# Adaptive-norm block with recurrent, Fourier and gated mixing, then squared-ReLU feed-forward

A Trainium2 kernel in Tile, and a series of changes to it. Each change is traced through the code, then its result is given.

The kernel keeps activations transposed in `HL` as float32r high and low halves, and `mm3` forms each product from three matmuls. Python generators started by `spawn` emit norm and residual work between matmuls whenever `pump` finds them due on a matmul-time clock. Most of the feed-forward runs as seven-product blocks: `FF1` multiplies combined weights with `hT`, `FF2` multiplies combined weights with combined activations, and the sorted list `ev` interleaves their loads, preparations and steps. Pool tags "t", "h", "r" and "y" supply rotating SBUF slots and tag "b" the eight PSUM banks. Dependencies on tiles order the engines, while `behind` and `hlsplit` add explicit issue-order edges.

## The inputs

The reference program's inputs, by name, type and shape:

~~~text
x: float32 [1, 1024, 1024]
c: float32 [1, 1024]
w_ada: float32 [1, 1024, 6144]
b_ada: float32 [1, 6144]
g_pre_mix: float32 [1, 1024]
g_post_mix: float32 [1, 1024]
w_in: float32 [1, 1024, 1792]
gm_ln_g: float32 [1, 256]
gm_ln_b: float32 [1, 256]
gm_w_s: float32 [1, 4, 128, 128]
gm_b_s: float32 [1, 4, 128]
rg_conv_w: float32 [1, 4, 512]
rg_conv_b: float32 [1, 512]
rg_w_a: float32 [1, 2, 8, 64, 64]
rg_b_a: float32 [1, 2, 8, 64]
rg_w_x: float32 [1, 2, 8, 64, 64]
rg_b_x: float32 [1, 2, 8, 64]
rg_lam: float32 [1, 2, 8, 64]
ft_w: float32 [1, 4, 64, 64]
ft_b: float32 [1, 4, 64]
g_mix_out: float32 [1, 1024]
w_out: float32 [1, 1024, 1024]
g_pre_ff: float32 [1, 1024]
g_post_ff: float32 [1, 1024]
w_ff1: float32 [1, 1024, 4096]
w_ff2: float32 [1, 4096, 1024]
~~~

## The kernel

This version passes the check below. Parts that the changes do not touch are left out, as marked.

~~~python
from contextlib import nullcontext
import concourse.bass as bass
import concourse.tile as tile
from concourse import mybir
from concourse._compat import with_exitstack
F32 = mybir.dt.float32
F32R = mybir.dt.float32r
AF = mybir.ActivationFunctionType
ALU = mybir.AluOpType
PSUM = bass.MemoryType.PSUM
MUL, ADD, SUB = ALU.mult, ALU.add, ALU.subtract
D = 1024
S = 1024
DFF = 4096
NK = 8
EPS = 1e-6
HALF = ((0, 512), (512, 1024))
PV = {}
_n = 0
for _name, _w in (("b_ada", 48), ("g_pre_mix", 8), ("g_post_mix", 8), ("g_pre_ff", 8), ("g_post_ff", 8),
                  ("g_mix_out", 8), ("conv_w", 16), ("conv_b", 4), ("b_a", 8), ("b_x", 8), ("lam", 8),
                  ("ft_b", 2), ("ln_g", 2), ("ln_b", 2)):
    PV[_name] = (_n, _w)
    _n += _w
NPV = _n
@with_exitstack
def trunk(ctx, tc, xT, c, pv, ident, w_ada, w_k, w_in, w_v, gates, k1, k2, k3, gmft, w_out, w_ff1, w_ff2, out):
    nc = tc.nc
    const = ctx.enter_context(tc.tile_pool(name="const", bufs=1))
    pool = ctx.enter_context(tc.tile_pool(name="pool", bufs=19))
    psum = ctx.enter_context(tc.tile_pool(name="psum", bufs=8, space=PSUM))
    dram = ctx.enter_context(tc.tile_pool(name="dram", bufs=1, space=bass.MemoryType.DRAM))
    V, A, G, T = nc.vector, nc.scalar, nc.gpsimd, nc.tensor
    def tt(name, dt=F32, n=1024):
        return pool.tile([128, n], dt, tag="t", name=name)
    def th(name, dt=F32, n=512):
        return pool.tile([128, n], dt, tag="h", name=name, bufs=9)
    def pb(name="pb"):
        return psum.tile([128, 512], F32, tag="b", name=name)
    def pa(name="pa"):
        return [pb(name), pb(name)]
    def act2(out, ps, func, **kw):
        for h, (a, b) in enumerate(HALF):
            A.activation(out=out[:, a:b], in_=ps[h], func=func, **kw)
    def ctile(name, n, dt=F32, bufs=1):
        return const.tile([128, n], dt, name=name, tag=name, bufs=bufs)
    pvt = ctile("pvt", NPV)
    idt = ctile("idt", 128)
    ones = ctile("ones", 128)
    eps = ctile("eps", 1)
    mod = ctile("mod", 48)
    ab = ctile("ab", 56)
    sp = ctile("sp", 64)
    HL = const.tile([128, 8, 2, 1024], F32R, name="HL", tag="HL")
    big = const.tile([128, 8, 1024], F32, name="big", tag="big")
    x1d = dram.tile([8, 128, 1024], F32, name="x1d", tag="x1d")
    a1, b1, a2, b2, g1, g2, bp1 = (ab[:, i * 8:i * 8 + 8] for i in range(7))
    def col(name, i, n=1):
        a = PV[name][0] + i
        return pvt[:, a:a + n]
    clock = [0.0]
    tasks = []
    busy = [False]
    class Task:
        def __init__(self, gen, delay):
            self.gen, self.at, self.done = gen, clock[0] + delay, False
            tasks.append(self)
        def step(self):
            busy[0] = True
            try:
                self.at = clock[0] + (next(self.gen) or 0.0)
            except StopIteration:
                self.done = True
                tasks.remove(self)
            busy[0] = False
    def spawn(gen, delay=0.0):
        return Task(gen, delay)
    def pump():
        if busy[0]:
            return
        n = 0
        while n < 64:
            due = [t for t in tasks if t.at <= clock[0]]
            if not due:
                return
            min(due, key=lambda t: t.at).step()
            n += 1
    def join(*ts):
        for t in ts:
            while not t.done:
                t.step()
    pe = [None]
    def behind():
        return tc.issue_after(pe[0]) if pe[0] is not None else nullcontext()
    def mm(o, w, x, start, stop, more=False):
        pe[0] = T.matmul(o, w, x, start=start, stop=stop, skip_group_check=more).ins
        n = 1
        for d in o.shape[1:]:
            n *= d
        clock[0] += n / 2400.0 * (4 if w.dtype == F32 else 1)
    def mm3(outs, wh, wl, xs, start, stop, more=False):
        n = len(outs)
        for i in range(n):
            mm(outs[i], wh, xs[i][0], start, False, more)
        for i in range(n):
            mm(outs[i], wh, xs[i][1], False, False, more)
        for i in range(n):
            mm(outs[i], wl, xs[i][0], False, stop, more)
        pump()
    def load(src, n=1024, name="raw", tag="r"):
        r = pool.tile([128, n], F32, tag=tag, name=name, bufs={"r": 4}.get(tag))
        nc.sync.dma_start(out=r, in_=src)
        return r
    def split(src, n=1024, hi=None, lo=None, eng=None):
        hi = tt("hi", F32R, n) if hi is None else hi
        lo = tt("lo", F32R, n) if lo is None else lo
        A.copy(hi, src)
        (eng or V).tensor_tensor(out=lo, in0=src, in1=hi, op=SUB)
        return hi, lo
    wlist = []
    for m in (0, 1, 4, 5):
        wlist.append((("in", m), w_in[m], G))
    for i in range(2):
        wlist.append((("v", i), w_v[i], G))
    for m in (6, 7):
        wlist.append((("in", m), w_in[m], G))
    KO = (6, 7, 0, 1, 2, 3, 4, 5)
    for k in KO:
        wlist.append((("out", k), w_out[k], G))
    for f in range(4):
        wlist.append((("1", f), w_ff1[f], V))
    for b in (0, 1):
        for f in (2 * b, 2 * b + 1):
            wlist.append((("2", f), w_ff2[f], V))
    for f in (30, 31):
        wlist.append((("2", f), w_ff2[f], V))
    windex = {key: i for i, (key, _, _) in enumerate(wlist)}
    wtile, wpos = {}, [0]
    def prep_to(i):
        while wpos[0] <= min(i, len(wlist) - 1):
            key, src, eng = wlist[wpos[0]]
            wtile[key] = split(load(src, tag="r"), eng=eng)
            wpos[0] += 1
    def want(key, ahead=2):
        prep_to(windex[key] + ahead)
        return wtile[key]
    def hx(k, a, b):
        return HL[:, k, 0, a:b], HL[:, k, 1, a:b]
    def rstd(ss, n, dst, w=512):
        c = w // 128
        with behind():
            for i in range(c):
                mm(dst[:, i:i + 1], ss[:, i * 128:(i + 1) * 128], ones[:, 0:1], True, True)
        sd = ctile("sd", 8, bufs=4)
        dg = ctile("dg", 512)
        A.activation(out=sd[:, 0:c], in_=dst[:, 0:c], func=AF.Sqrt, scale=1.0 / n, bias=eps)
        V.reciprocal(sd[:, 4:4 + c], sd[:, 0:c])
        V.tensor_tensor(out=dg[:, 0:w].rearrange("p (i j) -> p i j", i=c),
                        in0=idt.unsqueeze(1).to_broadcast([128, c, 128]),
                        in1=sd[:, 4:4 + c].unsqueeze(2).to_broadcast([128, c, 128]), op=MUL)
        yield 2.6
        with behind():
            mm(dst[:, 0:w], ones, dg[:, 0:w], True, True)
    def run(gen):
        for _ in gen:
            pass
    nc.sync.dma_start(out=pvt, in_=pv)
    cond = tt("cond")
    nc.sync.dma_start(out=cond, in_=c)
    G.memset(ones, 1.0)
    G.memset(eps, EPS)
    def load_x(hh, m):
        a, b = HALF[hh]
        nc.sync.dma_start(out=big[:, m:m + 2, a:b], in_=xT[m:m + 2, :, a:b].rearrange("m p s -> p m s"))
    for m in range(0, 8, 2):
        load_x(0, m)
        if m == 0:
            nc.sync.dma_start(out=idt, in_=ident)
    sg = tt("sg")
    A.activation(out=sg, in_=cond, func=AF.Tanh, scale=0.5)
    V.tensor_scalar(out=sg, in0=sg, scalar1=1.0, scalar2=0.5, op0=ADD, op1=MUL)
    V.tensor_tensor(out=cond, in0=cond, in1=sg, op=MUL)
    def xsum(hh, m, ss, eng):
        a, b = HALF[hh]
        for k in (m, m + 1):
            if k == 0:
                A.activation(out=ss, in_=big[:, k, a:b], func=AF.Square)
                continue
            sq = th("sq")
            A.activation(out=sq, in_=big[:, k, a:b], func=AF.Square)
            eng.tensor_tensor(out=ss, in0=ss, in1=sq, op=ADD)
    wr, ar, wka, wkb = {}, {}, {}, {}
    def stage_load(k):
        wr[k] = load(w_k[k], 768, "wkr", "r")
        ar[k] = (load(w_ada[8 + k], tag="t"), load(w_ada[k], tag="t"))
    def stage_mod(k):
# ... lines 197 to 203 left out
        if k % 2 == 0:
            wka[k // 2] = tt("wka", F32R)
        wa, wb = wka[k // 2], tt("wkb", F32R)
        o = (k % 2) * 512
        split(raw[:, 0:256], 256, wa[:, o:o + 256], wa[:, o + 256:o + 512])
        split(raw[:, 256:768], 512, wb[:, 0:512], wb[:, 512:1024])
        wkb[k] = wb
        A.activation(out=r0, in_=r0, func=AF.Copy, accum_out=mod[:, k:k + 1])
        V.tensor_scalar(out=b1[:, k:k + 1], in0=mod[:, k:k + 1], scalar1=col("b_ada", k), scalar2=None, op0=ADD)
    def stage_h(k, hh, rx):
        a, b = HALF[hh]
        xk = big[:, k, a:b]
        V.scalar_tensor_tensor(out=xk, in0=xk, scalar=a1[:, k:k + 1], in1=rx[hh], op0=MUL, op1=MUL)
        A.activation(out=HL[:, k, 0, a:b], in_=xk, func=AF.Identity, bias=b1[:, k:k + 1])
        V.scalar_tensor_tensor(out=HL[:, k, 1, a:b], in0=xk, scalar=b1[:, k:k + 1], in1=HL[:, k, 0, a:b],
                               op0=ADD, op1=SUB)
    def kw(k, m):
        if m < 2:
            o = (k % 2) * 512 + m * 128
            return wka[k // 2][:, o:o + 128], wka[k // 2][:, o + 256:o + 384]
        o = (m - 2) * 128
        return wkb[k][:, o:o + 128], wkb[k][:, o + 512:o + 640]
    def stage_mm(k, hh, ps, ms):
        for m in ms:
            mm3([ps[m]], *kw(k, m), [hx(k, *HALF[hh])], k == 0, k == 7)
    rx = pa("rx")
    ss0 = th("ss")
    for m in range(0, 8, 2):
        xsum(0, m, ss0, V)
    stage_load(0)
    stage_load(1)
    V.tensor_scalar(out=bp1, in0=col("b_ada", 8, 8), scalar1=1.0, scalar2=None, op0=ADD)
    run(rstd(ss0, D, rx[0]))
    stage_mod(0)
    stage_h(0, 0, rx)
    stage_load(2)
    stage_mod(1)
    ss1 = th("ss")
    ps = [pb("zk%d" % i) for i in range(6)]
    def evac_z(m, ps, hh, eng):
        a, b = HALF[hh]
        src = ps[m]
        if eng is A:
            A.copy(big[:, 2 + m, a:b], src)
        else:
            V.tensor_copy(big[:, 2 + m, a:b], src)
    for k in range(8):
# ... lines 251 to 301 left out
    def ada(blk):
        r = load(w_ada[blk], tag="r")
        V.scalar_tensor_tensor(out=r, in0=r, scalar=1.0, in1=cond, op0=MUL, op1=MUL,
                               accum_out=mod[:, blk:blk + 1])
    def vec(dst, blk, gname, one):
        V.tensor_tensor(out=dst, in0=mod[:, blk:blk + 8], in1=col("b_ada", blk, 8), op=ADD)
        if one:
            V.tensor_scalar(out=dst, in0=dst, scalar1=1.0, scalar2=None, op0=ADD)
        if gname:
            V.tensor_tensor(out=dst, in0=dst, in1=col(gname, 0, 8), op=MUL)
    def ada_all():
        for blk in range(16, 48):
            ada(blk)
            yield 2.6
        vec(g1, 16, "g_post_mix", False)
        vec(b2, 24, None, False)
        vec(a2, 32, "g_pre_ff", True)
        vec(g2, 40, "g_post_ff", False)
    def z_mm(m, halves=(0, 1), p=None, ahead=2):
        wh, wl = want(("in", m), ahead)
        p = pa("z") if p is None else p
        for k in range(8):
            cs = slice(k * 128, k * 128 + 128)
            mm3([p[h] for h in halves], wh[:, cs], wl[:, cs],
                [hx(k, *HALF[h]) for h in halves], k == 0, k == 7)
        return p
    xr_t, xs_t = {}, {}
    def conv(t):
        z = big[:, 2 + t, :]
        xr = tt("xr")
        V.tensor_scalar(out=xr, in0=z, scalar1=col("conv_w", 8 + t), scalar2=col("conv_b", t), op0=MUL, op1=ADD)
        for k, (o0, o1, i0, i1) in ((0, (2, 1024, 0, 1022)), (1, (1, 1024, 0, 1023)), (3, (0, 1023, 1, 1024))):
            V.scalar_tensor_tensor(out=xr[:, o0:o1], in0=z[:, i0:i1], scalar=col("conv_w", k * 4 + t),
                                   in1=xr[:, o0:o1], op0=MUL, op1=ADD)
            yield 0.9
        xr_t[t] = xr
        xs_t[t] = split(xr)
    gs_t = {}
    def gate_w(t):
        gr = load(gates[t], 512, "graw")
        gs = tt("gs", F32R)
        split(gr, 512, gs[:, 0:512], gs[:, 512:1024])
        gs_t[t] = gs
# ... lines 345 to 405 left out
    def ysplit(k, hh):
        a, b = HALF[hh]
        split(big[:, k, a:b], 512, HL[:, k, 0, a:b], HL[:, k, 1, a:b])
# ... lines 409 to 425 left out
    def ft_fold(t):
        z = big[:, 6 + t, :]
        P = tt("pq")
# ... lines 429 to 432 left out
        F = tt("fo")
# ... lines 434 to 443 left out
    def ft_g():
        gt = th("ftg")
        p = pb("gp")
        for t in range(2):
            for i in range(2):
                o = (t * 2 + i) * 128
                mm(p[:, o:o + 128], kt[2][:, 514 + i * 128:642 + i * 128], gm[:, 768 + t * 128:896 + t * 128],
                   True, True)
        A.copy(gt, p)
        return gt
    def ft_a(t, F, ex, gt):
        p = pa("fa")
        for j in range(8):
            o = (t * 2 + j // 4) * 128
            mm(p[j // 4][:, (j % 4) * 128:(j % 4) * 128 + 128], F[:, j * 128:j * 128 + 128], gt[:, o:o + 128], True, True)
            pump()
        q = pb("fx")
        mm(q[:, 0:128], ex, gt[:, t * 256:t * 256 + 128], True, True)
        at, ax = tt("at"), th("ax", F32, 128)
        act2(at, p, AF.Copy)
        A.copy(ax, q[:, 0:128])
        return at, ax
# ... lines 466 to 490 left out
    def rg_all():
        for t in range(4):
            if t + 1 < 4:
                gate_w(t + 1)
                nxt = conv(t + 1)
            else:
                nxt = iter(())
            for w in rg(t):
                yield w
                next(nxt, None)
            for w in nxt:
                yield w
# ... lines 503 to 519 left out
    F = [ft_fold(t) for t in range(2)]
    for t in range(1):
        act2(big[:, t, :], z_mm(t, ahead=1), AF.Copy)
    FA = [ft_a(t, *F[t], gt) for t in range(2)]
# ... lines 524 to 546 left out
    def vchunk(n):
        return vs[n // 4][:, (n % 4) * 256:(n % 4) * 256 + 256]
# ... lines 549 to 564 left out
    def smix():
# ... lines 566 to 571 left out
        for t in range(2):
            cs = slice(t * 128, t * 128 + 128)
            V.scalar_tensor_tensor(out=tg[:, cs], in0=p[:, cs], scalar=col("ln_b", t), in1=bsb[:, cs],
                                   op0=MUL, op1=ADD)
        out = []
        for t in range(2):
            p = pa("sp")
            for n in range(8):
                for h in (2 * t, 2 * t + 1):
                    q = (h % 2) * 64
                    mm(p[n // 4][q:q + 64, (n % 4) * 128:(n % 4) * 128 + 128], vchunk(n)[:, h * 64:h * 64 + 64],
                       wsT[:, h * 128:h * 128 + 128], True, True)
                pump()
            s = tt("sg")
            for h, (a, b) in enumerate(HALF):
                V.scalar_tensor_tensor(out=s[:, a:b].rearrange("p (n q) -> p n q", n=4),
                                       in0=p[h].rearrange("p (n q) -> p n q", n=4), scalar=col("ln_g", t),
                                       in1=tg[:, t * 128:t * 128 + 128].unsqueeze(1).to_broadcast([128, 4, 128]),
                                       op0=MUL, op1=ADD)
            out.append(s)
        return out
    def gate(t, p, halves):
        a, b = HALF[halves[0]][0], HALF[halves[-1]][1]
        g = th("gg", F32, b - a)
        for h in halves:
            A.activation(out=g[:, HALF[h][0] - a:HALF[h][1] - a], in_=p[h], func=AF.Gelu_apprx_tanh)
        y = big[:, 2 + t, a:b]
        V.tensor_tensor(out=y, in0=y, in1=g, op=MUL)
    pz = [pa("z"), pa("z")]
    for t in range(2):
        z_mm(6 + t, (0,), pz[t])
        gate(2 + t, pz[t], (0,))
    join(tln)
    sgt = smix()
    for t in range(2):
        V.tensor_tensor(out=big[:, t, :], in0=big[:, t, :], in1=sgt[t], op=MUL)
    tgf.append(spawn(norm_group((0, 1), 256), 2.0))
    def norm_rg(hh):
        a, b = HALF[hh]
        s = th("gss")
        for j, k in enumerate((2, 3, 4, 5)):
            if j == 0:
                A.activation(out=s, in_=big[:, k, a:b], func=AF.Square)
            else:
                q = th("gsq")
                A.activation(out=q, in_=big[:, k, a:b], func=AF.Square)
                V.tensor_tensor(out=s, in0=s, in1=q, op=ADD)
        yield 2.6
        rp = pb("grs")
        yield from rstd(s, 512, rp)
        for k in (2, 3, 4, 5):
            yk = big[:, k, a:b]
            V.scalar_tensor_tensor(out=yk, in0=yk, scalar=col("g_mix_out", k), in1=rp, op0=MUL, op1=MUL)
            ysplit(k, hh)
    tn0 = spawn(norm_rg(0), 0.6)
    for t in range(2):
        z_mm(6 + t, (1,), pz[t])
        gate(2 + t, pz[t], (1,))
    join(*tgf)
    for k in KO[0:4]:
        ysplit(k, 0)
    for k in KO[0:4]:
        ysplit(k, 1)
    tn1 = spawn(norm_rg(1), 0.6)
    osum = {}
    def o_evac(m, hh, p):
        a, b = HALF[hh]
        A.copy(big[:, m, a:b], p)
        if m == 0:
            osum[hh] = th("os")
            A.activation(out=osum[hh], in_=p, func=AF.Square)
        else:
            q = th("oq")
            A.activation(out=q, in_=p, func=AF.Square)
            V.tensor_tensor(out=osum[hh], in0=osum[hh], in1=q, op=ADD)
    def proj(hh, outer, late):
        a, b = HALF[hh]
        n = 4 if outer else 0
        ps = [pb("op%d" % i) for i in range(n)]
        for j, k in enumerate(KO if outer else ()):
            if j == 4:
                join(*late)
            wh, wl = want(("out", k))
            for m in range(n):
                cs = slice(m * 128, m * 128 + 128)
                mm3([ps[m]], wh[:, cs], wl[:, cs], [hx(k, a, b)], j == 0, j == 7)
        for m in range(n):
            o_evac(m, hh, ps[m])
        for m in range(n, 8):
            q = pb("op")
            cs = slice(m * 128, m * 128 + 128)
            for j, k in enumerate(KO):
                wh, wl = wtile["out", k]
                mm3([q], wh[:, cs], wl[:, cs], [hx(k, a, b)], j == 0, j == 7)
            o_evac(m, hh, q)
    def load_half(src, m, hh):
        a, b = HALF[hh]
        xh = pool.tile([128, 512], F32, tag="y", name="xh", bufs=6)
        nc.sync.dma_start(out=xh, in_=src[m][:, a:b])
        return xh
    def resid(hh):
        a, b = HALF[hh]
        r1 = pb("r1")
        yield from rstd(osum[hh], D, r1)
        s = th("xs")
        for m in range(8):
            o = big[:, m, a:b]
            V.scalar_tensor_tensor(out=o, in0=o, scalar=g1[:, m:m + 1], in1=r1, op0=MUL, op1=MUL)
            V.tensor_tensor(out=o, in0=o, in1=load_half(xT, m, hh), op=ADD)
            nc.scalar.dma_start(out=x1d[m][:, a:b], in_=o)
            if m == 0:
                A.activation(out=s, in_=o, func=AF.Square)
            else:
                q = th("xq")
                A.activation(out=q, in_=o, func=AF.Square)
                V.tensor_tensor(out=s, in0=s, in1=q, op=ADD)
            yield 2.1
        yield 2.0
        r2 = pb("r2")
        yield from rstd(s, D, r2)
        for m in range(8):
            o = big[:, m, a:b]
            u = th("u2")
            V.scalar_tensor_tensor(out=u, in0=o, scalar=a2[:, m:m + 1], in1=r2, op0=MUL, op1=MUL)
            A.activation(out=HL[:, m, 0, a:b], in_=u, func=AF.Identity, bias=b2[:, m:m + 1])
            V.scalar_tensor_tensor(out=HL[:, m, 1, a:b], in0=u, scalar=b2[:, m:m + 1], in1=HL[:, m, 0, a:b],
                                   op0=ADD, op1=SUB)
            yield 1.2
    proj(0, True, (tn0,))
    join(tn1, tad)
    tr0 = spawn(resid(0), 0.5)
    proj(1, False, ())
    join(tr0)
    ft = {}
    def ff1(f, halves, ahead=2):
        wh, wl = want(("1", f), ahead)
        p = {h: pb("f1") for h in halves}
        a, b = HALF[halves[0]][0], HALF[halves[-1]][1]
        if len(halves) == 2:
            hi, lo = tt("fh", F32R), tt("fl", F32R)
            for h in halves:
                ft[f, h] = (hi[:, HALF[h][0]:HALF[h][1]], lo[:, HALF[h][0]:HALF[h][1]])
            ft[f] = (hi, lo)
        else:
            hl = tt("fhl", F32R)
            hi, lo = ft[f, halves[0]] = hl[:, 0:512], hl[:, 512:1024]
        for k in range(8):
            cs = slice(k * 128, k * 128 + 128)
            mm3([p[h] for h in halves], wh[:, cs], wl[:, cs],
                [hx(k, *HALF[h]) for h in halves], k == 0, k == 7)
        r = tt("fr", F32, b - a)
        for h in halves:
            A.activation(out=r[:, HALF[h][0] - a:HALF[h][1] - a], in_=p[h], func=AF.Relu)
        A.activation(out=hi, in_=r, func=AF.Square)
        V.tensor_tensor(out=r, in0=r, in1=r, op=MUL)
        V.tensor_tensor(out=lo, in0=r, in1=hi, op=SUB)
    def ff2(b, halves, first, ahead=2):
        fs = (2 * b, 2 * b + 1)
        ws = [want(("2", f), ahead) for f in fs]
        for m in range(8):
            p = {h: pb("f2") for h in halves}
            cs = slice(m * 128, m * 128 + 128)
            for j, f in enumerate(fs):
                mm3([p[h] for h in halves], ws[j][0][:, cs], ws[j][1][:, cs],
                    [ft[f, h] for h in halves], j == 0, j == 1)
            for h in halves:
                acc = big[:, m, HALF[h][0]:HALF[h][1]]
                if first:
                    V.tensor_copy(acc, p[h])
                else:
                    V.tensor_tensor(out=acc, in0=acc, in1=p[h], op=ADD)
    order = [None]
    def hlsplit(raw, eng, name):
        t = tt(name, F32R)
        with tc.issue_after(order[0]) if order[0] is not None else nullcontext():
            order[0] = A.copy(t[:, 0:512], raw).ins
        eng.tensor_tensor(out=t[:, 512:1024], in0=raw, in1=t[:, 0:512], op=SUB)
        return t[:, 0:512], t[:, 512:1024]
    def comb(x, y, op, eng, name):
        t = th(name)
        eng.tensor_tensor(out=t, in0=x, in1=y, op=op)
        return t
    hT = {}
    def h_comb(p):
        def raw(k, h):
            t = th("hr")
            a, b = HALF[h]
            G.tensor_tensor(out=t, in0=HL[:, k, 0, a:b], in1=HL[:, k, 1, a:b], op=ADD)
            return t
        b11, b12 = raw(p, 0), raw(p, 1)
        T1 = comb(b12, b11, SUB, V, "hT")
# ... lines 763 to 769 left out
        hT["M6", p] = hlsplit(T2, V, "hc")
        dst = HL[:, p, 0, 512:1024], HL[:, p, 1, 512:1024]
        A.copy(dst[0], T4)
        V.tensor_tensor(out=dst[1], in0=T4, in1=dst[0], op=SUB)
        hT["M4", p] = dst
        hT["M1", p] = hx(p, 0, 512)
        hT["M2", p] = hx(4 + p, 0, 512)
        hT["M3", p] = hx(4 + p, 512, 1024)
    O1 = ("M1", "M2", "M6", "M5", "M7", "M4", "M3")
    O2 = ("M2", "M1", "M4", "M5", "M7", "M3", "M6")
    class FF1:
        def __init__(self, b):
            self.b, self.S, self.W = b, {}, {}
        def load(self):
            b = self.b
            wa, wb = (load(w_ff1[f]) for f in (2 * b, 2 * b + 1))
            self.a = wa[:, 0:512], wa[:, 512:1024], wb[:, 0:512], wb[:, 512:1024]
        def prep(self, i):
            a11, a12, a21, a22 = self.a
            S, q = self.S, O1[i]
            if q == "M6":
                S[1] = comb(a21, a22, ADD, G, "S1")
                S[2] = comb(S[1], a11, SUB, G, "S2")
            raw = {"M1": lambda: a11, "M2": lambda: a12, "M4": lambda: a22, "M5": lambda: S[1],
                   "M6": lambda: S[2], "M7": lambda: comb(a11, a21, SUB, G, "S3"),
                   "M3": lambda: comb(a12, S[2], SUB, V, "S4")}[q]()
            self.W[q] = hlsplit(raw, G, "wc")
        def step(self, i):
            q = O1[i]
            if i == 0:
                self.y = [pool.tile([128, 512], F32, tag="y", name="y", bufs=6) for _ in range(4)]
            c11, c12, c21, c22 = self.y
            first = q != "M2"
            if first:
                self.p = pb("f1")
                if q == "M5":
                    self.p5 = self.p
            p = self.p
            wh, wl = self.W.pop(q)
            for k in range(4):
                cs = slice(k * 128, k * 128 + 128)
                mm3([p], wh[:, cs], wl[:, cs], [hT[q, k]], first and k == 0, k == 3, not first)
            if q == "M1":
                A.copy(c21, p)
            elif q == "M2":
                A.activation(out=c11, in_=p, func=AF.Relu)
                A.activation(out=c11, in_=c11, func=AF.Square)
            elif q == "M6":
                V.tensor_tensor(out=c21, in0=c21, in1=p, op=ADD)
            elif q == "M5":
                V.tensor_tensor(out=c12, in0=c21, in1=p, op=ADD)
            elif q == "M7":
                V.tensor_tensor(out=c21, in0=c21, in1=p, op=ADD)
                V.tensor_tensor(out=c22, in0=c21, in1=self.p5, op=ADD)
            elif q == "M4":
                V.tensor_tensor(out=c21, in0=c21, in1=p, op=SUB)
                self.act(c21)
            else:
                V.tensor_tensor(out=c12, in0=c12, in1=p, op=ADD)
                self.act(c12)
                self.act(c22)
                ya_t[self.b] = self.y
        def act(self, c):
            A.activation(out=c, in_=c, func=AF.Relu)
            A.activation(out=c, in_=c, func=AF.Square)
    class FF2:
        def __init__(self, b):
            self.b, self.S, self.W, self.X = b, {}, {}, {}
        def load(self):
            b = self.b
            ra, rb = (load(w_ff2[f]) for f in (2 * b, 2 * b + 1))
            self.a = ra[:, 0:512], rb[:, 0:512], ra[:, 512:1024], rb[:, 512:1024]
        def prep(self, i):
            a11, a12, a21, a22 = self.a
            S, q = self.S, O2[i]
            if q == "M5":
                S[1] = comb(a21, a22, ADD, G, "S1")
            if q == "M3":
                S[2] = comb(S[1], a11, SUB, G, "S2")
            raw = {"M1": lambda: a11, "M2": lambda: a12, "M4": lambda: a22, "M5": lambda: S[1],
                   "M6": lambda: S[2], "M7": lambda: comb(a11, a21, SUB, G, "S3"),
                   "M3": lambda: comb(S[2], a12, SUB, V, "S4")}[q]()
            self.W[q] = hlsplit(raw, G, "wc")
        def xprep(self, i):
            b11, b12, b21, b22 = ya_t[self.b]
            S, q = self.S, O2[i]
            if q == "M4":
                S["T1"] = comb(b12, b11, SUB, V, "T1")
                S["T2"] = comb(b22, S["T1"], SUB, V, "T2")
            raw = {"M1": lambda: b11, "M2": lambda: b21, "M3": lambda: b22, "M5": lambda: S["T1"],
                   "M6": lambda: S["T2"], "M4": lambda: comb(S["T2"], b21, SUB, V, "T4"),
                   "M7": lambda: comb(b22, b12, SUB, V, "T3")}[q]()
            self.X[q] = hlsplit(raw, V, "xc")
        def step(self, i):
            q = O2[i]
            first = q not in ("M1", "M5", "M3")
            if first:
                self.p = [pb("f2") for _ in range(4)]
            ps = self.p
            wh, wl = self.W.pop(q)
            x = self.X.pop(q)
            for m in range(4):
                cs = slice(m * 128, m * 128 + 128)
                mm3([ps[m]], wh[:, cs], wl[:, cs], [x], first, True, not first)
            for m in range(4):
                acc, op = {"M2": (big[:, 4 + m, 0:512], SUB), "M1": (big[:, m, 0:512], ADD),
                           "M4": (big[:, 4 + m, 0:512], SUB), "M5": (big[:, 4 + m, 512:1024], ADD),
                           "M7": (big[:, 4 + m, 0:512], ADD), "M3": (big[:, m, 512:1024], ADD),
                           "M6": (big[:, 4 + m, 0:512], ADD)}[q]
                V.tensor_tensor(out=acc, in0=acc, in1=ps[m], op=op)
    ya_t = {}
    def last(b, lo, hi):
        fs = (2 * b, 2 * b + 1)
        ws = [want(("2", f)) for f in fs]
        n = hi - lo
        sm = th("fs", F32, n)
        for m in range(8):
            p = pb("f3")[:, 0:n]
            cs = slice(m * 128, m * 128 + 128)
            for j, f in enumerate(fs):
                mm3([p], ws[j][0][:, cs], ws[j][1][:, cs], [(ft[f][0][:, lo:hi], ft[f][1][:, lo:hi])], j == 0, j == 1)
            acc = big[:, m, lo:hi]
            V.tensor_tensor(out=acc, in0=acc, in1=p, op=ADD)
            if m == 0:
                A.activation(out=sm, in_=acc, func=AF.Square)
            else:
                q = th("fq", F32, n)
                A.activation(out=q, in_=acc, func=AF.Square)
                V.tensor_tensor(out=sm, in0=sm, in1=q, op=ADD)
        return sm
    def finish(sm, lo, hi):
        n = hi - lo
        xin = []
        for m in range(0, 8, 2):
            xh = tt("xh", F32, 2 * n).rearrange("p (m s) -> p m s", m=2)
            nc.sync.dma_start(out=xh, in_=x1d[m:m + 2, :, lo:hi].rearrange("m p s -> p m s"))
            xin.append(xh)
        r = pb("r3")
        yield from rstd(sm, D, r, n)
        for m in range(8):
            o = big[:, m, lo:hi]
            V.scalar_tensor_tensor(out=o, in0=o, scalar=g2[:, m:m + 1], in1=r[:, 0:n], op0=MUL, op1=MUL)
            (G if m % 3 == 1 else V).tensor_tensor(out=o, in0=o, in1=xin[m // 2][:, m % 2, :], op=ADD)
            if m % 2 == 1:
                nc.sync.dma_start(out=out[m - 1:m + 1, :, lo:hi].rearrange("m p s -> p m s"),
                                  in_=big[:, m - 1:m + 1, lo:hi])
            yield 0.9
    tr1 = spawn(resid(1), 0.5)
    for f in range(4):
        ff1(f, (0,), min(2, 3 - f))
    ff2(0, (0,), True, 1)
    ff2(1, (0,), False, 0)
    join(tr1)
    def h_all():
        for p in range(4):
            h_comb(p)
            yield 4.0
    B0 = 2
    b1s = {b: FF1(b) for b in range(B0, 16)}
    b2s = {b: FF2(b) for b in range(B0, 15)}
    b1s[B0].load()
    for f in range(4):
        ff1(f, (1,))
    th_ = spawn(h_all(), 0.0)
    ff2(0, (1,), True)
    ff2(1, (1,), False)
    join(th_)
    for m in range(4):
        V.tensor_tensor(out=big[:, m, 512:1024], in0=big[:, 4 + m, 512:1024], in1=big[:, m, 512:1024], op=SUB)
        V.tensor_tensor(out=big[:, 4 + m, 512:1024], in0=big[:, 4 + m, 512:1024], in1=big[:, 4 + m, 0:512], op=SUB)
        V.tensor_tensor(out=big[:, 4 + m, 0:512], in0=big[:, 4 + m, 0:512], in1=big[:, m, 0:512], op=SUB)
    OFF, LEAD, XLEAD, LOAD = 3.0, 4.0, 3.0, 8.0
    ev = []
    for b in range(B0, 16):
        t0 = 14.0 * (b - B0)
        if b > B0:
            ev.append((t0 - LOAD, b1s[b].load, ()))
        for i in range(7):
            ev.append((t0 + 2 * i - LEAD, b1s[b].prep, (i,)))
            ev.append((t0 + 2 * i, b1s[b].step, (i,)))
        if b < 15:
            t0 += 14.0 + OFF
            ev.append((t0 - LOAD, b2s[b].load, ()))
            for i in range(7):
                ev.append((t0 + 2 * i - LEAD, b2s[b].prep, (i,)))
                ev.append((t0 + 2 * i - XLEAD, b2s[b].xprep, (i,)))
                ev.append((t0 + 2 * i, b2s[b].step, (i,)))
    for _, fn, args in sorted(ev, key=lambda e: e[0]):
        fn(*args)
    for j, f in enumerate((30, 31)):
        hi, lo = tt("fh", F32R), tt("fl", F32R)
        for h, (a, b) in enumerate(HALF):
            split(ya_t[15][2 * j + h], 512, hi[:, a:b], lo[:, a:b])
        ft[f] = (hi, lo)
    for m in range(4):
        V.tensor_tensor(out=big[:, 4 + m, 0:512], in0=big[:, 4 + m, 0:512], in1=big[:, m, 0:512], op=ADD)
    for m in range(4):
        G.tensor_tensor(out=big[:, 4 + m, 512:1024], in0=big[:, 4 + m, 512:1024], in1=big[:, 4 + m, 0:512], op=ADD)
        G.tensor_tensor(out=big[:, m, 512:1024], in0=big[:, 4 + m, 512:1024], in1=big[:, m, 512:1024], op=SUB)
    tf = None
    for lo, hi in ((0, 512), (512, 768), (768, 1024)):
        sm = last(15, lo, hi)
        if tf is not None:
            join(tf)
        tf = spawn(finish(sm, lo, hi), 0.6)
    join(tf)
def _layout(inp):
    import numpy as np
    f = lambda n: np.asarray(inp[n])
    cols = lambda v: v.reshape(-1, 128).T
    dt = f("x").dtype
    pv = np.concatenate([
        cols(f("b_ada")[0]), cols(f("g_pre_mix")[0]), cols(f("g_post_mix")[0]), cols(f("g_pre_ff")[0]),
        cols(f("g_post_ff")[0]), cols(f("g_mix_out")[0]), cols(f("rg_conv_w")[0].reshape(-1)),
        cols(f("rg_conv_b")[0]), cols(f("rg_b_a")[0].reshape(-1)), cols(f("rg_b_x")[0].reshape(-1)),
        cols(f("rg_lam")[0].reshape(-1)), cols(f("ft_b")[0].reshape(-1)), cols(f("gm_ln_g")[0]),
        cols(f("gm_ln_b")[0])], axis=1)
    w_in = f("w_in")[0]
    wi = w_in.reshape(8, 128, 14, 128).transpose(2, 1, 0, 3).reshape(14, 128, 1024)[:8]
    wv = w_in[:, 256:512].reshape(2, 4, 128, 256).transpose(0, 2, 1, 3).reshape(2, 128, 1024)
    gates = np.zeros((4, 128, 2, 2, 128), dt)
    for j, n in enumerate(("rg_w_a", "rg_w_x")):
        w = f(n)[0].reshape(2, 4, 2, 64, 64)
        for e in range(2):
            gates[:, e * 64:e * 64 + 64, :, j, e * 64:e * 64 + 64] = w[:, :, e].transpose(1, 2, 0, 3)
    gates = gates.reshape(4, 128, 512)
    ftw = np.zeros((128, 2, 128), dt)
    w = f("ft_w")[0].reshape(2, 2, 64, 64)
    for e in range(2):
        ftw[e * 64:e * 64 + 64, :, e * 64:e * 64 + 64] = w[:, e].transpose(1, 0, 2)
    bs = np.repeat(f("gm_b_s")[0].reshape(2, 2, 1, 128), 64, axis=2).reshape(2, 128, 128).transpose(1, 0, 2)
    gmft = np.concatenate([f("gm_w_s")[0].transpose(2, 0, 1).reshape(128, 512), bs.reshape(128, 256),
                           ftw.reshape(128, 256)], axis=1)
    tw = 2 * np.pi / S
    t = np.arange(128)[:, None]
    p = np.arange(257)[None, :]
    o = 2 * np.arange(256)[None, :] + 1
    c2 = np.zeros((128, 257))
    c2[0] = 1.0 - 2.0 * (np.arange(257) % 2)
    k1 = np.concatenate([np.cos(tw * (2 * p * t % S)), np.cos(tw * (2 * p * (t + 128) % S)), c2], axis=1)
    u = np.arange(64)
    ang = 2 * np.pi * (u[:, None] * u[None, :] % 64) / 64
    ch = np.zeros((128, 2, 128))
    for e in range(2):
        ch[e * 64:e * 64 + 64, 0, e * 64:e * 64 + 64] = np.cos(ang) / 256
        ch[e * 64:e * 64 + 64, 1, e * 64:e * 64 + 64] = np.sin(ang) / 256
    k2 = np.concatenate([np.sin(tw * (2 * p * t % S)), np.sin(tw * (2 * p * (t + 128) % S)), ch.reshape(128, 256)], axis=1)
    k3 = np.concatenate([np.cos(tw * (o * t % S)), np.cos(tw * (o * (t + 128) % S)),
                         np.sin(tw * (o * (t + 1) % S)), np.sin(tw * (o * (t + 129) % S))], axis=1)
    f32 = np.float32
    return {
        "xT": f("x")[0].T.reshape(8, 128, 1024),
        "c": np.broadcast_to(f("c")[0], (128, 1024)),
        "pv": pv,
        "ident": np.eye(128, dtype=f32),
        "w_ada": f("w_ada")[0].T.reshape(48, 128, 1024),
        "w_k": w_in[:, 1024:].reshape(8, 128, 768),
        "w_in": wi,
        "w_v": wv,
        "gates": gates,
        "k1": k1.astype(f32), "k2": k2.astype(f32), "k3": k3.astype(f32),
        "gmft": gmft,
        "w_out": f("w_out")[0].reshape(8, 128, 1024),
        "w_ff1": f("w_ff1")[0].reshape(8, 128, 32, 128).transpose(2, 1, 0, 3).reshape(32, 128, 1024),
        "w_ff2": f("w_ff2")[0].reshape(32, 128, 1024),
    }
def kernel(**inputs):
# ... lines 1037 to 1041 left out
    for name, a in _layout(inputs).items():
        a = np.ascontiguousarray(a)
        arrays[f"in_{name}_dram"] = a
        args.append(nc.dram_tensor(f"in_{name}_dram", a.shape, mybir.dt.from_np(a.dtype), kind="ExternalInput").ap())
    args.append(nc.dram_tensor("out_0_dram", (8, 128, 1024), F32, kind="ExternalOutput").ap())
    with tile.TileContext(nc) as tc:
        trunk(tc, *args)
    r = run_bass_kernel_spmd(nc, [arrays], core_ids=[0])
    o = r.results[0]["out_0_dram"].reshape(1024, 1024)
    return np.ascontiguousarray(o.T)[None]
~~~

## The check

Each version is built for the chip and then run in the instruction-level simulator with its race detector on. The run must end, and the outputs must be finite and agree with the reference within bounds. A version can fail by a data race (a PSUM bank conflict among them), a semaphore race, a deadlock, NaN or inf, wrong values, a read of memory that it has not written, or a refusal by the build. The simulator fills memory that was never written with NaN and refuses most reads of bytes that still belong to an earlier tile. Tile gives a tile its slot at its first write; tiles of one tag take their slots in the order in which the code first writes them, while other ready work may be reordered; a deadlock over slots is found when the kernel is built.

## Change 1, to the kernel above

This one passes the check and is taken as given; a later change starts from it.

~~~diff
--- before.py
+++ after.py
@@ -27,14 +27,14 @@
 def trunk(ctx, tc, xT, c, pv, ident, w_ada, w_k, w_in, w_v, gates, k1, k2, k3, gmft, w_out, w_ff1, w_ff2, out):
     nc = tc.nc
     const = ctx.enter_context(tc.tile_pool(name="const", bufs=1))
-    pool = ctx.enter_context(tc.tile_pool(name="pool", bufs=19))
+    pool = ctx.enter_context(tc.tile_pool(name="pool", bufs=20))
     psum = ctx.enter_context(tc.tile_pool(name="psum", bufs=8, space=PSUM))
     dram = ctx.enter_context(tc.tile_pool(name="dram", bufs=1, space=bass.MemoryType.DRAM))
     V, A, G, T = nc.vector, nc.scalar, nc.gpsimd, nc.tensor
     def tt(name, dt=F32, n=1024):
         return pool.tile([128, n], dt, tag="t", name=name)
     def th(name, dt=F32, n=512):
-        return pool.tile([128, n], dt, tag="h", name=name, bufs=9)
+        return pool.tile([128, n], dt, tag="h", name=name, bufs=7)
     def pb(name="pb"):
         return psum.tile([128, 512], F32, tag="b", name=name)
     def pa(name="pa"):
@@ -148,9 +148,11 @@
         return HL[:, k, 0, a:b], HL[:, k, 1, a:b]
     def rstd(ss, n, dst, w=512):
         c = w // 128
+        ss = ss if isinstance(ss, list) else [ss]
         with behind():
             for i in range(c):
-                mm(dst[:, i:i + 1], ss[:, i * 128:(i + 1) * 128], ones[:, 0:1], True, True)
+                for j, t in enumerate(ss):
+                    mm(dst[:, i:i + 1], t[:, i * 128:(i + 1) * 128], ones[:, 0:1], j == 0, j == len(ss) - 1)
         sd = ctile("sd", 8, bufs=4)
         dg = ctile("dg", 512)
         A.activation(out=sd[:, 0:c], in_=dst[:, 0:c], func=AF.Sqrt, scale=1.0 / n, bias=eps)
~~~

## Change 2, on top of change 1

~~~diff
--- before.py
+++ after.py
@@ -34,7 +34,7 @@
     def tt(name, dt=F32, n=1024):
         return pool.tile([128, n], dt, tag="t", name=name)
     def th(name, dt=F32, n=512):
-        return pool.tile([128, n], dt, tag="h", name=name, bufs=7)
+        return pool.tile([128, n], dt, tag="h", name=name, bufs=8)
     def pb(name="pb"):
         return psum.tile([128, 512], F32, tag="b", name=name)
     def pa(name="pa"):
@@ -107,9 +107,10 @@
         for i in range(n):
             mm(outs[i], wl, xs[i][0], False, stop, more)
         pump()
+    ld = [None]
     def load(src, n=1024, name="raw", tag="r"):
         r = pool.tile([128, n], F32, tag=tag, name=name, bufs={"r": 4}.get(tag))
-        nc.sync.dma_start(out=r, in_=src)
+        ld[0] = nc.sync.dma_start(out=r, in_=src).ins
         return r
     def split(src, n=1024, hi=None, lo=None, eng=None):
         hi = tt("hi", F32R, n) if hi is None else hi
@@ -668,7 +669,7 @@
             o_evac(m, hh, q)
     def load_half(src, m, hh):
         a, b = HALF[hh]
-        xh = pool.tile([128, 512], F32, tag="y", name="xh", bufs=6)
+        xh = pool.tile([128, 512], F32, tag="y", name="xh", bufs=5)
         nc.sync.dma_start(out=xh, in_=src[m][:, a:b])
         return xh
     def resid(hh):
@@ -799,7 +800,7 @@
         def step(self, i):
             q = O1[i]
             if i == 0:
-                self.y = [pool.tile([128, 512], F32, tag="y", name="y", bufs=6) for _ in range(4)]
+                self.y = [pool.tile([128, 512], F32, tag="y", name="y", bufs=5) for _ in range(4)]
             c11, c12, c21, c22 = self.y
             first = q != "M2"
             if first:
@@ -884,7 +885,7 @@
         fs = (2 * b, 2 * b + 1)
         ws = [want(("2", f)) for f in fs]
         n = hi - lo
-        sm = th("fs", F32, n)
+        sm = [th("fs", F32, n) for _ in range(2)]
         for m in range(8):
             p = pb("f3")[:, 0:n]
             cs = slice(m * 128, m * 128 + 128)
@@ -892,30 +893,74 @@
                 mm3([p], ws[j][0][:, cs], ws[j][1][:, cs], [(ft[f][0][:, lo:hi], ft[f][1][:, lo:hi])], j == 0, j == 1)
             acc = big[:, m, lo:hi]
             V.tensor_tensor(out=acc, in0=acc, in1=p, op=ADD)
-            if m == 0:
-                A.activation(out=sm, in_=acc, func=AF.Square)
+            if m < 2:
+                A.activation(out=sm[m], in_=acc, func=AF.Square)
             else:
                 q = th("fq", F32, n)
                 A.activation(out=q, in_=acc, func=AF.Square)
-                V.tensor_tensor(out=sm, in0=sm, in1=q, op=ADD)
+                (G if m % 2 else V).tensor_tensor(out=sm[m % 2], in0=sm[m % 2], in1=q, op=ADD)
         return sm
+    def load_x1(lo, hi):
+        n = hi - lo
+        g = 1024 // n
+        xin = []
+        for m in range(0, 8, g):
+            xh = tt("xh", F32, g * n).rearrange("p (m s) -> p m s", m=g)
+            with tc.issue_after(ld[0]):
+                nc.sync.dma_start(out=xh, in_=x1d[m:m + g, :, lo:hi].rearrange("m p s -> p m s"))
+            xin += [xh[:, i, :] for i in range(g)]
+        return xin
     def finish(sm, lo, hi):
         n = hi - lo
-        xin = []
-        for m in range(0, 8, 2):
-            xh = tt("xh", F32, 2 * n).rearrange("p (m s) -> p m s", m=2)
-            nc.sync.dma_start(out=xh, in_=x1d[m:m + 2, :, lo:hi].rearrange("m p s -> p m s"))
-            xin.append(xh)
+        xin = load_x1(lo, hi)
         r = pb("r3")
         yield from rstd(sm, D, r, n)
         for m in range(8):
             o = big[:, m, lo:hi]
             V.scalar_tensor_tensor(out=o, in0=o, scalar=g2[:, m:m + 1], in1=r[:, 0:n], op0=MUL, op1=MUL)
-            (G if m % 3 == 1 else V).tensor_tensor(out=o, in0=o, in1=xin[m // 2][:, m % 2, :], op=ADD)
+            G.tensor_tensor(out=o, in0=o, in1=xin[m], op=ADD)
             if m % 2 == 1:
                 nc.sync.dma_start(out=out[m - 1:m + 1, :, lo:hi].rearrange("m p s -> p m s"),
                                   in_=big[:, m - 1:m + 1, lo:hi])
             yield 0.9
+    def last128(b, lo, hi):
+        fs = (2 * b, 2 * b + 1)
+        ws = [want(("2", f)) for f in fs]
+        xh = tt("xh").rearrange("p (m s) -> p m s", m=8)
+        with tc.issue_after(ld[0]):
+            nc.sync.dma_start(out=xh, in_=x1d[:, :, lo:hi].rearrange("m p s -> p m s"))
+        r = pb("r4")
+        sq, og = [], []
+        for g in range(2):
+            p = pb("f4")
+            for i in range(4):
+                cs = slice((g * 4 + i) * 128, (g * 4 + i) * 128 + 128)
+                for j, f in enumerate(fs):
+                    mm3([p[:, i * 128:i * 128 + 128]], ws[j][0][:, cs], ws[j][1][:, cs],
+                        [(ft[f][0][:, lo:hi], ft[f][1][:, lo:hi])], j == 0, j == 1)
+            acc = big[:, 4 * g:4 * g + 4, lo:hi]
+            V.tensor_tensor(out=acc, in0=acc, in1=p.rearrange("p (m s) -> p m s", m=4), op=ADD)
+            q = th("fq")
+            A.activation(out=q.rearrange("p (m s) -> p m s", m=4), in_=acc, func=AF.Square)
+            sq += [q[:, i * 128:i * 128 + 128] for i in range(4)]
+        for m in range(8):
+            A.activation(out=big[:, m, lo:hi], in_=big[:, m, lo:hi], func=AF.Copy, scale=g2[:, m:m + 1])
+        with behind():
+            for i, q in enumerate(sq):
+                mm(r[:, 0:1], q, ones[:, 0:1], i == 0, i == 7)
+        sd = ctile("sd", 8, bufs=4)
+        dg = th("dgl", F32, 128)
+        A.activation(out=sd[:, 0:1], in_=r[:, 0:1], func=AF.Sqrt, scale=1.0 / D, bias=eps)
+        V.reciprocal(sd[:, 4:5], sd[:, 0:1])
+        V.tensor_scalar(out=dg[:, 0:128], in0=idt, scalar1=sd[:, 4:5], scalar2=None, op0=MUL)
+        yield 0.5
+        with behind():
+            mm(r[:, 0:128], ones, dg[:, 0:128], True, True)
+        for g in range(2):
+            acc = big[:, 4 * g:4 * g + 4, lo:hi]
+            V.tensor_tensor(out=acc, in0=acc, in1=r[:, 0:128].unsqueeze(1).to_broadcast([128, 4, 128]), op=MUL)
+            V.tensor_tensor(out=acc, in0=acc, in1=xh[:, 4 * g:4 * g + 4, :], op=ADD)
+            nc.sync.dma_start(out=out[4 * g:4 * g + 4, :, lo:hi].rearrange("m p s -> p m s"), in_=acc)
     tr1 = spawn(resid(1), 0.5)
     for f in range(4):
         ff1(f, (0,), min(2, 3 - f))
@@ -968,13 +1013,12 @@
     for m in range(4):
         G.tensor_tensor(out=big[:, 4 + m, 512:1024], in0=big[:, 4 + m, 512:1024], in1=big[:, 4 + m, 0:512], op=ADD)
         G.tensor_tensor(out=big[:, m, 512:1024], in0=big[:, 4 + m, 512:1024], in1=big[:, m, 512:1024], op=SUB)
-    tf = None
-    for lo, hi in ((0, 512), (512, 768), (768, 1024)):
-        sm = last(15, lo, hi)
-        if tf is not None:
-            join(tf)
-        tf = spawn(finish(sm, lo, hi), 0.6)
-    join(tf)
+    sm = last(15, 0, 512)
+    tf = spawn(finish(sm, 0, 512), 3.0)
+    sm = last(15, 512, 896)
+    tg = spawn(finish(sm, 512, 896), 2.4)
+    run(last128(15, 896, 1024))
+    join(tf, tg)
 def _layout(inp):
     import numpy as np
     f = lambda n: np.asarray(inp[n])
~~~

The change sets tag "h" to 8 slots and "y" to 5, splits the sums in `last`, and finishes the final columns through `load_x1` and `last128`. Two things are to be checked: whether five "y" slots let `FF1.step` write its tiles while `FF2.xprep` still reads the previous block's, and whether each 128-column group in `f4` is complete before the next group's start flag clears its bank.

With the earlier block's `FF2` based at 17, the next `FF1.step` first writes c21 at 14, c11 at 16, c12 at 20 and c22 at 22. At c11 four old tiles and c21 hold all five slots. `xprep(0)` and `xprep(1)`, which split b21 and b11, sort ahead of `step(1)`. T1, T2 and T4 need only finished old tiles and "h" slots, five of eight with S1 and S2, and no issue edge binds `comb`. They run, b11 and b21 are released, and c11 proceeds. At c12 b12, b22 and three new tiles make five; T3 sorts ahead of `step(4)` and frees b12 for c22.

Each `f4` column group is six matmuls, start on the first and stop on the sixth, all written before the next group's start. Matmuls complete in program order, the Trainium skill (TensorE: Matmul & The Clock Gate) states, and a start clears bits, not data, so finished groups survive until the vector add.

`last128` takes `dgl` from "h", so it does not queue for the single `dg` that the second `finish` holds across `yield 2.6`.

Verdict: it passes the check.

Result: the version passed the check.

## Change 3, to the kernel above

~~~diff
--- before.py
+++ after.py
@@ -108,7 +108,7 @@
             mm(outs[i], wl, xs[i][0], False, stop, more)
         pump()
     def load(src, n=1024, name="raw", tag="r"):
-        r = pool.tile([128, n], F32, tag=tag, name=name, bufs={"r": 4}.get(tag))
+        r = pool.tile([128, n], F32, tag=tag, name=name, bufs={"r": 3}.get(tag))
         nc.sync.dma_start(out=r, in_=src)
         return r
     def split(src, n=1024, hi=None, lo=None, eng=None):
@@ -666,7 +666,7 @@
             o_evac(m, hh, q)
     def load_half(src, m, hh):
         a, b = HALF[hh]
-        xh = pool.tile([128, 512], F32, tag="y", name="xh", bufs=6)
+        xh = pool.tile([128, 512], F32, tag="y", name="xh", bufs=5)
         nc.sync.dma_start(out=xh, in_=src[m][:, a:b])
         return xh
     def resid(hh):
@@ -797,7 +797,7 @@
         def step(self, i):
             q = O1[i]
             if i == 0:
-                self.y = [pool.tile([128, 512], F32, tag="y", name="y", bufs=6) for _ in range(4)]
+                self.y = [pool.tile([128, 512], F32, tag="y", name="y", bufs=5) for _ in range(4)]
             c11, c12, c21, c22 = self.y
             first = q != "M2"
             if first:
~~~

The change reduces tag "r", used by `load`, from 4 slots to 3, and tag "y" from 6 to 5. Two things are to be checked: whether the `FF1.load` and `FF2.load` tiles can all obtain "r" slots under the copy order that `hlsplit` fixes through `order[0]`, and whether `FF1.step` can obtain "y" slots while `FF2.xprep` still needs the previous block's `ya_t`.

In `ev`, `b1s[3].load` stands at 6 and `b2s[2].load` at 9. Block 2's own `FF1` pair is last read at 6 and 8, so `wa`, `wb` and then `ra` take the three "r" slots and `rb` waits. `b2s[2].prep(0)` at 13 copies `rb[:, 0:512]`, and `tc.issue_after(order[0])` puts every later `hlsplit` copy behind that one.

`ra` still owes M1's copy at 15 and `wb` owes a22's copy in `prep(5)` at 20; both are behind it. `wa` is freed by S4 at 22, whose "h" first write follows `b2s[2]`'s S1 at 19, and that S1 reads a22 in `rb`. So `rb` waits for one of three slots and each holder waits for `rb`.

For "y", block 2's four tiles and the new c21 fill five slots, and c11 waits. b21, b11 and b22 await `xprep` copies behind the stuck copy, and b12 awaits T3, behind that S1 in "h" order. This wait follows from the first; the "r" circle closes without it, and the build deadlocks.

Verdict: it deadlocks.

Result: the version deadlocked.

~~~text
DeadlockException: Deadlock detected!
Tile raw_3587 (needed by I-3588, InstDMACopy from kernel.py::112) is waiting for a slot of tag 'r' of pool 'pool' (bufs=3); all of that tag's slots are held by raw_3561, raw_3563, raw_3585.
Tile y_3635 (needed by I-3678, InstActivation from kernel.py::815) is waiting for a slot of tag 'y' (without tag= or offset=, a tile's tag is its name) of pool 'pool' (bufs=5); all of that tag's slots are held by y_3483, y_3484, y_3485, y_3486, y_3637.
If the tiles on a line above must be live at the same time, raise bufs= for their tag or give some of them another tag.
  line 1047, in kernel: with tile.TileContext(nc) as tc:
~~~

## Change 4, on top of change 2

~~~diff
--- before.py
+++ after.py
@@ -27,14 +27,14 @@
 def trunk(ctx, tc, xT, c, pv, ident, w_ada, w_k, w_in, w_v, gates, k1, k2, k3, gmft, w_out, w_ff1, w_ff2, out):
     nc = tc.nc
     const = ctx.enter_context(tc.tile_pool(name="const", bufs=1))
-    pool = ctx.enter_context(tc.tile_pool(name="pool", bufs=20))
+    pool = ctx.enter_context(tc.tile_pool(name="pool", bufs=19))
     psum = ctx.enter_context(tc.tile_pool(name="psum", bufs=8, space=PSUM))
     dram = ctx.enter_context(tc.tile_pool(name="dram", bufs=1, space=bass.MemoryType.DRAM))
     V, A, G, T = nc.vector, nc.scalar, nc.gpsimd, nc.tensor
     def tt(name, dt=F32, n=1024):
         return pool.tile([128, n], dt, tag="t", name=name)
     def th(name, dt=F32, n=512):
-        return pool.tile([128, n], dt, tag="h", name=name, bufs=8)
+        return pool.tile([128, n], dt, tag="h", name=name, bufs=9)
     def pb(name="pb"):
         return psum.tile([128, 512], F32, tag="b", name=name)
     def pa(name="pa"):
~~~

The change gives tag "t" 19 slots instead of 20 and tag "h" 9 instead of 8, leaving the rest as it was. Two things are to be checked: whether 19 "t" slots hold the `hT` tiles, the prefetched weights and the `wc` and `xc` tiles without a circular wait, and whether the `xh` tiles of `load_x1` and `last128` find slots beside `ft` and `ws`.

`want` in the last `ff2(1, (1,), False)` reaches two entries past `("2", 3)`, so the pairs of `("2", 30)` and `("2", 31)` hold four "t" slots. In `hT`, M1 to M4 lie in `HL`; M5, M6 and M7 for four p make twelve tiles. Three slots remain. `order[0]` lines up the copies in step order: an `FF1` `wc`, then the `wc` and `xc` of the `FF2` step after it. A step's matmuls read no tile written after its own, and evacuations waiting for "y" hold no `wc`. The earliest unfinished step either has its tiles, runs and frees them, or lacks one or two tiles and finds at least two of the three slots open for them, and its copies read only what earlier code loaded, combined or evacuated. No circle forms.

At the tail `ws` is four tiles and `ft[30]`, `ft[31]` four. `load_x1(0, 512)` has `g` 2 and four `xh`; for 512 to 896, `1024 // 384` is 2 and again four. `last128` adds one `xh`; its two `fq` come from tag "h". The sum is 17 of 19, even with none of these released early. Tags "t" and "h" together need 76 + 18 = 94 KiB, against 96 in the version it starts from.

Verdict: it passes the check.

Result: the version passed the check.
